# A change to a kernel

A Trainium2 kernel in raw Bass. Each change is traced through the code before it is run; then its result is given, and at the end why.

## The inputs

From the reference program:

~~~python
D_MODEL = 1024
BATCH = 1
SEQ = 256
DEPTH = 2
HEAD_DIM = 64
ATT_HEADS = D_MODEL // HEAD_DIM
ATT_WIDTH = ATT_HEADS * HEAD_DIM
ROT_DIM = HEAD_DIM // 4
ROPE_THETA = 500000.0
DILATED_PATTERNS = ((128, 1), (512, 4), (2048, 16))
MAX_REACH = 2048
Q_BLOCK = 128
SSM_WIDTH = D_MODEL // 2
SSM_GROUP = 16
SSM_GROUPS = SSM_WIDTH // SSM_GROUP
SSM_STATE = 64
POOL_WIDTH = 2 * D_MODEL
POOL_WINDOWS = (2, 4, 8, 16)
POOL_GROUP = POOL_WIDTH // len(POOL_WINDOWS)
EVEN_IN = 4 * ATT_WIDTH + 2 * SSM_WIDTH
EVEN_OUT = ATT_WIDTH + SSM_WIDTH
ODD_IN = 2 * POOL_WIDTH
N_EVEN = (DEPTH + 1) // 2
N_ODD = DEPTH // 2
RMS_EPS = 1e-6
RET_HEAD_DIM = 128
RET_WIDTH = D_MODEL // 2
RET_HEADS = RET_WIDTH // RET_HEAD_DIM
HGRN_HEAD_DIM = 128
HGRN_WIDTH = D_MODEL - RET_WIDTH
HGRN_HEADS = HGRN_WIDTH // HGRN_HEAD_DIM
MIX_WIDTH = RET_WIDTH + HGRN_WIDTH
IN_WIDTHS = [RET_WIDTH] * 4 + [HGRN_WIDTH] * 5
IN_COLS = sum(IN_WIDTHS)
RET_CHUNK = 128
HGRN_CHUNK = 64
ROPE_BASE = 10000.0
def setup_inputs(seed=0):
    out = dict(first_inputs(seed))
    for name, value in second_inputs(seed + 1).items():
        if name != "x":
            out[name + "_2"] = value
    return out
def setup_inputs(seed=0):
    import zlib
    import numpy as np
    out = dict(_drawn_inputs(seed))
    spreads = {}
    factors = {'ssm_a_re': 8.0,
     'ssm_glu_b': 5.917,
     'norm1_g_2': 2.822,
     'ret_norm_g_2': 6.363,
     'hgrn_norm_g_2': 6.573,
     'lower_bounds_2': 8.0,
     'norm2_g_2': 4.292,
     'final_norm_g_2': 2.832}
    for name, (base, spread) in spreads.items():
        noise = np.random.default_rng([zlib.crc32(name.encode()), seed]).standard_normal(out[name].shape)
        drawn = base * np.exp(spread * noise) if base else spread * noise
        out[name] = __import__('jax').numpy.asarray(drawn.astype(out[name].dtype))
    for name, factor in factors.items():
        out[name] = (out[name] * factor).astype(out[name].dtype)
    return out
~~~

## The kernel

This version passes the check below. Parts that the changes do not touch are left out, as marked.

~~~python
from contextlib import ExitStack
import math
import numpy as np
import concourse.bass as bass
from concourse import mybir
F32 = mybir.dt.float32
F32R = mybir.dt.float32r
U8 = mybir.dt.uint8
ALU = mybir.AluOpType
ACT = mybir.ActivationFunctionType
X = mybir.AxisListType.X
P = 128
S = 256
D = 1024
NT = S // P
DC = D // P
HEADS, HD = 16, 64
ROT = HD // 4
SSM_W, SSM_G, SSM_H, SSM_N = 512, 32, 16, 64
SSM_TILES = SSM_G * SSM_N // P
WINDOWS = (2, 4, 8, 16)
POOL_W = 2048
RH, RD = 4, 128
LEVELS = 8
NE, CAP, FF = 16, 32, 1024
EPS = 1e-6
RING = 6
EXTRA, EXTRA_AT = 3, 5632
WHEEL = RING + EXTRA
TURN_E = 3
SLOT = 4096
MASKED = -1e30
ROUND = 12582912.0
TURN = 6.283185
VEC = {}
_at = 0
for _name, _n in [("pre0", 8), ("pre1", 8), ("n1_0", 8), ("n1_1", 8), ("n2_0", 8), ("n2_1", 8),
                  ("n2p_0", 8), ("n2p_1", 8), ("ret_0", 4), ("hgrn_0", 4), ("ret_1", 4), ("hgrn_1", 4),
                  ("pscale", 16), ("glu_b", 4), ("ssm_d", 4), ("lb0", 4), ("lb1", 4),
# ... lines 40 to 42 left out
NVEC = _at
CON = {}
# ... lines 45 to 49 left out
NCON = _at
# ... lines 51 to 90 left out
STATE_SLOT = [0, 1] + [4 + (23 - 4) * n // (SSM_TILES - 1) for n in range(SSM_TILES)]
HEAD_STEPS = {8: (0, 1, 2, 2, 3), 9: (3, 4, 5, 7, 8), 10: (8, 9, 10, 12, 13), 11: (13, 14, 15, 17, 18)}
class Chain:
    def __init__(self, eng, sem):
        self.eng, self.sem, self.n = eng, sem, 0
    def go(self, ins):
        self.n += 1
        ins.then_inc(self.sem, 1)
    def settle(self):
        self.eng.wait_ge(self.sem, self.n)
    def link(self, ins):
        self.go(ins)
        self.settle()
def build(nc, a, out):
    with ExitStack() as ctx:
        def sb(name, shape, dt=F32):
            return ctx.enter_context(nc.sbuf_tensor(name, shape, dt))
        def sem(name):
            return ctx.enter_context(nc.semaphore(name))
        WORK = 17920
        shared = [("ring", [P, RING, SLOT]), ("xs", [P, NT, D]), ("xT", [P, DC, S]), ("work", [P, WORK])]
        with ExitStack() as names:
            ring, xs, xT, work = [names.enter_context(nc.sbuf_tensor(n, shape, F32)) for n, shape in shared]
        ring_r, xs_r, xT_r, work_r = [sb(n + "_parts", shape, F32R) for n, shape in shared]
        x = sb("x", [P, NT, D])
        row = sb("row", [P, D])
        vec = sb("vec", [P, NVEC])
        con = sb("con", [P, NCON])
        ssq = sb("ssq", [P, NT])
        std = sb("std", [P, NT])
        rstd = sb("rstd", [P, NT])
        DP = [ctx.enter_context(nc.psum_tensor(f"dense{i}", [P, 2, 512], F32)) for i in range(2)]
        WB = [ctx.enter_context(nc.psum_tensor(f"bank{i}", [P, 512], F32)) for i in range(4)]
        def vc(name, c=None):
            lo, hi = VEC[name]
            return vec[:, lo:hi] if c is None else vec[:, lo + c:lo + c + 1]
        def cn(name):
            lo, hi = CON[name]
            return con[:, lo:hi]
        ident = cn("ident")
        def area(at, pattern, **sizes):
            n = 1
            for v in sizes.values():
                n *= v
            assert at + n <= WORK, (at, n)
            return work[:, at:at + n].rearrange(pattern, **sizes)
# ... lines 137 to 190 left out
        q2 = area(Q2_AT, "p (d n) -> p d n", d=2, n=RH * S)
# ... lines 192 to 195 left out
        DEC_AT = [13312, 15360, 16384, 16896, 17152, 17280, 17344]
        decays = area(13312, "p (d h s) -> p d h s", d=2, h=RH, s=S)
        kdiag = xs[:, 0, :].rearrange("p (h s) -> p h s", h=RH)
        kmix = [xs[:, 0, :], xs[:, 1, :]]
        decay = area(Q2_AT, "p (h i n) -> p h i n", h=RH, i=NT, n=S)
        rqT = area(K2_AT, "p (h s) -> p h s", h=RH, s=S)
        rkT = area(K2_AT + 1024, "p (h s) -> p h s", h=RH, s=S)
        rsc = [area(10240 + 512 * b, "p (i n) -> p i n", i=NT, n=S) for b in range(2)]
        mix = xs
        mT = area(0, "p (c s) -> p c s", c=8, s=S)
        m_hi = work_r[:, 2048:4096].rearrange("p (c s) -> p c s", c=8)
        m_lo = work_r[:, 0:2048].rearrange("p (c s) -> p c s", c=8)
        xeT = area(0, "p (k c) -> p k c", k=DC, c=CAP)
        xe = area(256, "p (b m) -> p b m", b=2, m=P)
        wsel = area(2560, "p (i q c) -> p i q c", i=NT, q=4, c=CAP)
        csel = area(2816, "p (i c) -> p i c", i=NT, c=CAP)
        wselT = area(3072, "p (i s) -> p i s", i=NT, s=P)
        sgate = area(3328, "p (n) -> p n", n=256)
        hid = area(3584, "p (m b) -> p m b", m=P, b=2)
        hidT = area(3840, "p (b c) -> p b c", b=2, c=P)
        ye = area(4096, "p (n) -> p n", n=256)
        affT = area(4608, "p (s) -> p s", s=S)[0:NE]
        selT = area(4864, "p (s) -> p s", s=S)[0:NE]
        rankT = area(5120, "p (s) -> p s", s=S)[0:NE]
        top8 = area(5376, "p (n) -> p n", n=8)[0:NE]
        affe = area(5384, "p (i e) -> p i e", i=NT, e=NE)
        aff = area(5416, "p (i e) -> p i e", i=NT, e=NE)
        slot = area(5448, "p (i e) -> p i e", i=NT, e=NE)
        zeros = area(5504, "p (n) -> p n", n=P)
        stat = sb("stat", [P, 8, 8])
        ones = sb("ones", [P, 1])
        lbt = sb("lbt", [P, 3, RH])
        wr = sb("wr", [P, 2, DC, NE])
        masks = sb("masks", [P, LEVELS, P], U8)
        raw_masks = q_tok[:, 0, :]
        units = []
        def by_columns(w, rows, lo, n):
            return w[0:rows, lo:lo + n].rearrange("(k p) n -> p k n", p=P), rows // P, n
        def by_rows(w, k0, nk):
            return w[k0 * P:(k0 + nk) * P, :].rearrange("(k p) n -> p k n", p=P), nk, w.shape[1]
# ... lines 236 to 246 left out
        FIRST2, OUT2, MOE = [], [], []
# ... lines 248 to 253 left out
                units.append(by_rows(a["w_out_2"][l], 4 * k, 4))
            MOE.append(len(units))
            units += [None] * (6 * NE)
        landed = [sem(f"landed{i}") for i in range(RING + EXTRA)]
        unit_done = sem("unit_done")
        WHOLE = (FIRST2[1],)
        SPLIT = [u for u in range(9, len(units)) if units[u] and u not in WHOLE]
        user, place, high_place, slot_no, count_in, loads = [], [], [], [], [], [0] * (RING + EXTRA)
        for u in range(len(units)):
            extra = [(u - m) % WHEEL - 2 for m in MOE if 0 <= u - m < 6 * NE and 2 <= (u - m) % WHEEL < 2 + EXTRA]
            two = u in SPLIT and 2 * units[u][1] * units[u][2] > SLOT
            place.append(None if extra else len(user))
            high_place.append(None if extra else place[u] + two)
            slot_no.append(RING + extra[0] if extra else place[u] % RING)
            loads[slot_no[u]] += 1
            count_in.append(loads[slot_no[u]])
            user += [] if extra else [u] * (1 + two)
        POOL_LOW = [9, 10, 11, 12, 13]
        PIECES = 8
        POOL_HIGH = [11, 12]
        SCALAR_HIGH = [u for u in SPLIT if u not in POOL_HIGH]
        VECTOR_LOW = [u for u in SPLIT if u not in POOL_LOW]
        QUARTERED = [FIRST2[l] + n for l in range(2) for n in (6, 7)]
        def vector_lows(u):
            return sum(4 if v in QUARTERED else 1 for v in VECTOR_LOW if v <= u)
        def free_at(t):
            return user[t - RING] + 1 if t >= RING else None
        def slot_of(u, parts=None):
            _, k, n = units[u]
            of = lambda mem, t, at=0: mem[:, t % RING, at:at + k * n].rearrange("p (k n) -> p k n", k=k)
            if not parts:
                return of(ring, place[u])
            return of(ring_r, high_place[u], SLOT // 2 if high_place[u] == place[u] else 0), of(ring_r, place[u])
        def slot_mem(s):
            return ring[:, s, :] if s < RING else work[:, EXTRA_AT + (s - RING) * SLOT:EXTRA_AT + (s - RING + 1) * SLOT]
        hi_done = sem("hi_done")
        lo_done = sem("lo_done")
        pool_lo_done = sem("pool_lo_done")
        mix_lo_done = sem("mix_lo_done")
        g_hi_done = sem("g_hi_done")
        x_hi_done = sem("x_hi_done")
        x_lo_done = sem("x_lo_done")
        gs_lo_done = sem("gs_lo_done")
        g_lo_done = sem("g_lo_done")
# ... lines 298 to 361 left out
        lg_ps = sem("lg_ps")
# ... lines 363 to 387 left out
        LV = 3 + 2 * (LEVELS - 1)
        block = ctx.enter_context(nc.Block())
        @block.sync
        def _(sp):
            sp.dma_start(x[:], a["x"][0].rearrange("(i p) n -> p i n", p=P)).then_inc(x_in, 16)
            sp.dma_start(vec[:], a["vectors"]).then_inc(small_in, 16)
            sp.dma_start(con[:], a["constants"]).then_inc(small_in, 16)
            sp.wait_ge(x_in, 16)
            def load(u):
                src, k, n = units[u]
                if place[u] >= RING:
                    sp.wait_ge(unit_done, free_at(place[u]))
                sp.dma_start(slot_of(u), src).then_inc(landed[place[u] % RING], 16)
            for u in range(FIRST2[0]):
                load(u)
            for l in range(2):
                for u in range(FIRST2[l], MOE[l]):
                    load(u)
                halves = [a[n][l].rearrange("e (p k) n -> e p k n", k=DC) for n in ("w_gate_2", "w_up_2")]
                down = a["w_down_2"][l].rearrange("e (q p b) n -> e p q b n", p=P, b=2)
                def load_moe(e, j, turn=None):
                    u = MOE[l] + j
                    s = slot_no[u]
                    if turn is not None:
                        sp.wait_ge(unit_done, turn * (6 * TURN_E) + (u - WHEEL + 1))
                    elif j >= WHEEL:
                        sp.wait_ge(unit_done, u - WHEEL + 1)
                    elif s >= RING:
                        sp.wait_ge(gm_sb, 4 * (l + 1))
                    else:
                        sp.wait_ge(unit_done, free_at(place[u]))
                    j = j % 6
                    if j < 4:
                        src = halves[j % 2][bass.ds(e, 1), :, 4 * (j // 2):4 * (j // 2) + 4, :]
                        src, dst = src.rearrange("o p k n -> (o p) k n"), slot_mem(s).rearrange("p (k n) -> p k n", k=4)
                    else:
                        src = down[bass.ds(e, 1), :, 2 * (j - 4):2 * (j - 4) + 2, :, :]
                        src = src.rearrange("o p q b n -> (o p) q (b n)")
                        dst = slot_mem(s).rearrange("p (q n) -> p q n", q=2)
                    sp.dma_start(dst, src).then_inc(landed[s], 16)
                for j in range(6 * TURN_E):
                    load_moe(j // 6, j)
# ... lines 430 to 432 left out
                for j in range(6 * TURN_E * (NE // TURN_E), 6 * NE):
                    load_moe(j // 6, j)
            sp.wait_ge(final_done, NT)
            sp.dma_start(out.rearrange("(i p) n -> p i n", p=P), xs[:]).then_inc(out_sent, 16)
            sp.wait_ge(out_sent, 16)
        @block.gpsimd
        def _(gp):
# ... lines 440 to 474 left out
            def low_part(u):
# ... lines 476 to 479 left out
                if u in POOL_HIGH:
                    gp.wait_ge(landed[slot_no[u]], 16 * count_in[u])
                    gp.wait_ge(unit_done, free_at(high_place[u]))
                    for k, n in pieces:
                        own.go(g.tensor_copy(hi[:, k, n], full[:, k, n]))
# ... lines 485 to 535 left out
        def _(act):
# ... lines 537 to 542 left out
            def load_sqrt():
                own.link(s.activation(warm[:], eps[:], ACT.Sqrt))
            def rms(i, src):
                own.link(s.activation(xs[:, i, :], src, ACT.Square, accum_out=ssq[:, i:i + 1]))
                s.activation(std[:, i:i + 1], ssq[:, i:i + 1], ACT.Sqrt, scale=1.0 / D, bias=eps[:]).then_inc(std_ready, 1)
            def norm_between(last, k):
                load_sqrt()
                for i in range(NT):
                    if i == 0:
                        act.wait_ge(tile0_ps, k)
                    else:
                        act.wait_ge(unit_done, last + 1)
                    rms(i, DP[i][:].rearrange("p a b -> p (a b)"))
                    act.wait_ge(x_ready, 2 * (k - 1) + i + 1)
                    rms(i, x[:, i, :])
            def tok_out(u, dst, lo, scale=1.0, d=None):
                act.wait_ge(unit_done, u + 1)
                s.activation(dst[:, :, lo:lo + 512], DP[u % 2 if d is None else d][:], ACT.Copy, scale=scale).then_inc(dense_out, 1)
            def t_out(u, dst, c0, func=ACT.Copy, d=None):
                act.wait_ge(unit_done, u + 1)
                s.activation(dst[:, c0:c0 + 4, :], DP[u % 2 if d is None else d][:].rearrange("p b (c s) -> p (b c) s", c=2),
                             func).then_inc(dense_out, 1)
# ... lines 565 to 579 left out
            def sincos(i):
                act.wait_ge(frac_ready, i + 1)
                if i >= 2:
                    act.wait_ge(cs_used, i - 1)
                s.activation(cs[i % 2], frac[i % 2], ACT.Sin, scale=TURN).then_inc(cs_ready, 1)
            def exps(h):
                act.wait_ge(sc_max, 2 * h + 2)
                s.activation(esc[h % 2][:, 0:1, :], esc[h % 2][:, 0:1, :], ACT.Exp, scale=-1.0,
                             bias=nmax[:, h, 0:1], accum_out=esum[:, h, 0:1]).then_inc(sc_exp, 1)
                s.activation(esc[h % 2][:, 1:3, :], esc[h % 2][:, 1:3, :], ACT.Exp, scale=-1.0,
                             bias=nmax[:, h, 1:2], accum_out=esum[:, h, 1:2]).then_inc(sc_exp, 1)
            def high_part(u):
                act.wait_ge(landed[place[u] % RING], 16 * count_in[u])
                if high_place[u] > place[u]:
                    act.wait_ge(unit_done, free_at(high_place[u]))
                s.activation(slot_of(u, True)[0], slot_of(u), ACT.Copy).then_inc(hi_done, 1)
            t_out(0, uT, 0)
            act.wait_ge(masks_set, 1)
# ... lines 598 to 612 left out
            for b in range(8):
                act.wait_ge(qk_ps, b + 1)
                dst = (qT if b < 4 else kT)[:, 2 * (b % 4):2 * (b % 4) + 2, :]
                s.activation(dst, WB[b % 4][:].rearrange("p (c s) -> p c s", c=2), ACT.Copy).then_inc(qk_sb, 1)
            s.activation(x0_hi, xT[:], ACT.Copy).then_inc(x_hi_done, 1)
            t_out(7, gsT, 0, ACT.Silu)
            for h in range(HEAD_STEPS[8][-1] - 1):
                exps(h)
            act.wait_ge(unit_done, 9)
            for c in range(4):
                s.activation(sg[:, c, :], DP[0][:, c // 2, (c % 2) * S:(c % 2 + 1) * S], ACT.Sigmoid,
# ... lines 624 to 656 left out
            for l in range(2):
# ... lines 658 to 662 left out
                t_out(u + 1, qs, 0, ACT.Silu, d=1)
                for d in range(2):
                    high_part(u + 4 + d)
                    act.wait_ge(unit_done, u + d + 3)
                    z = DP[d][:].rearrange("p b (c s) -> p (b c) s", c=2)
                    s.activation(decays[:, 1 - d], z, ACT.Sigmoid).then_inc(dense_out, 1)
                    s.activation(k2[:, d], z, ACT.Sigmoid, scale=-1.0).then_inc(dense_out, 1)
                def mixed_keys(n):
                    half = 1 << (n - 1)
                    dims = [[WORK, P], [2 * half, RH * S // (2 * half)], [RH * S + half, 2], [1, half]]
                    act.wait_ge(lv_ready, LV * l + (2 * n if n >= 2 else 3))
                    if n >= 2:
                        act.wait_ge(lv_ps, 9 * l + n - 1)
                    s.activation(kmix[n % 2].rearrange("p (m r n) -> p m r n", r=2, n=half),
                                 bass.AP(tensor=q2.tensor, offset=K2_AT, ap=dims), ACT.Copy).then_inc(km_ready, 1)
                mixed_keys(1)
                mixed_keys(2)
                high_part(u + 6)
                tok_out(u + 4, rq_tok, 0, d=0)
# ... lines 682 to 721 left out
                with act.Fori(0, NE) as e:
                    act.wait_ge(unit_done, e * 6 + (MOE[l] + 4))
                    s.activation(sgate, WB[0][:, 0:256], ACT.Silu).then_inc(sg_sb, 1)
                    act.wait_ge(gt_ps, e + ((NE + 1) * l + 2))
                    s.activation(wselT, WB[1][:, 256:512].rearrange("p (i s) -> p i s", i=NT), ACT.Copy).then_inc(gt_sb, 1)
                    act.wait_ge(ht_ps, e + (NE * l + 1))
                    s.activation(hidT, WB[2][:, 0:256].rearrange("p (b c) -> p b c", b=2), ACT.Copy).then_inc(ht_sb, 1)
                load_sqrt()
                for i in range(NT):
# ... lines 731 to 733 left out
        def _(dve):
# ... lines 735 to 739 left out
            def inverse(i):
                count["std"] += 1
                dve.wait_ge(std_ready, count["std"])
                own.link(v.reciprocal(rstd[:, i:i + 1], std[:, i:i + 1]))
            def normalise(i):
                inverse(i)
                ts(xs[:, i, :], x[:, i, :], rstd[:, i:i + 1], None, ALU.mult).then_inc(xs_ready, 1)
            def gain_out(i, name, low=None):
                for half in range(2):
# ... lines 749 to 759 left out
                    tt(xT[:, 4 * half:4 * half + 4, i * P:(i + 1) * P],
                       WB[2 * i + half][:].rearrange("p (c s) -> p c s", c=4), g, ALU.mult).then_inc(xT_ready, 1)
            def norm_between(k, name):
                dve.wait_ge(row_in, 16 * k)
                for i in range(NT):
                    inverse(i)
                    stt(xs[:, i, :], DP[i][:].rearrange("p b n -> p (b n)"), rstd[:, i:i + 1], row[:], ALU.mult,
                        ALU.mult).then_inc(dense_out, 1)
                    dve.wait_ge(dense_out, {1: 14, 2: 24}[k] + i + 1)
                    tt(x[:, i, :], x[:, i, :], xs[:, i, :], ALU.add).then_inc(x_ready, 1)
                    dve.wait_ge(x_ready, 2 * (k - 1) + i + 1)
                    normalise(i)
                    gain_out(i, name, x_lo if k == 1 else x_lo2)
# ... lines 773 to 777 left out
            def sm(n):
                return small[:, n, :]
# ... lines 780 to 863 left out
            def spread_heads(hb):
                dve.wait_ge(pv_done, 4 * hb + 4)
                own.link(v.reciprocal(erec[:, 4 * hb:4 * hb + 4, :], esum[:, 4 * hb:4 * hb + 4, :]))
                for i in range(NT):
                    src = WB[3][:].rearrange("p (h i n) -> p i h n", h=4, i=NT)[:, i]
                    rec = erec[:, 4 * hb:4 * hb + 4, i:i + 1].to_broadcast([P, 4, HD])
                    tt(att[:, i, 256 * hb:256 * hb + 256].rearrange("p (h n) -> p h n", h=4), src, rec,
                       ALU.mult).then_inc(o_sb, 1)
# ... lines 872 to 901 left out
            def low_part(u, quarter=None):
                dve.wait_ge(hi_done, SCALAR_HIGH.index(u) + 1)
                hi, lo = slot_of(u, True)
                if quarter is None:
                    tt(lo, slot_of(u), hi.bitcast(F32), ALU.subtract).then_inc(lo_done, 1)
                    return
                k = slice(units[u][1] * quarter // 4, units[u][1] * (quarter + 1) // 4)
                tt(lo[:, k], slot_of(u)[:, k], hi[:, k].bitcast(F32), ALU.subtract).then_inc(lo_done, 1)
# ... lines 910 to 922 left out
            for g, more in enumerate(((24, 25), (), (26,), ())):
                for u in more:
                    low_part(u)
                dve.wait_ge(unit_done, 23 + g)
                d = DP[g % 2]
                for c in range(4):
# ... lines 929 to 938 left out
            for l in range(2):
# ... lines 940 to 943 left out
                for d in range(2):
# ... lines 945 to 952 left out
                    if d == 1:
                        tt(kdiag, k2[:, 0], k2[:, 1], ALU.add).then_inc(lv_ready, 1)
                    tt(q2[:, 1 - d], flat(qs), flat(decays[:, 1 - d]), ALU.mult).then_inc(lv_ready, 1)
                    if d == 0:
                        low_part(u + 4)
                def pick(n):
                    dve.wait_ge(lv_ps, 9 * l + n + 1)
                    for tl in range(NT):
                        src = WB[2 * (n % 2) + tl][:].rearrange("p (h t) -> p h t", h=RH)
                        if n == 0:
                            ins = v.tensor_copy(pairs[:, tl], src)
                        elif n == LEVELS:
                            ins = v.tensor_copy(cross[:, tl], src)
                        else:
                            m = masks[:, n:n + 1, :].to_broadcast([P, RH, P])
                            ins = v.copy_predicated(pairs[:, tl], m, src)
                        ins.then_inc(lv_sb, 1)
                view = lambda at, dims: bass.AP(tensor=q2.tensor, offset=at, ap=[[WORK, P]] + dims)
                def operands(n):
                    half = 1 << (n - 2)
                    nb = RH * S // (2 * half)
                    M, D0 = 2 * nb, DEC_AT[n - 2]
                    both = [[RH * S + half, 2], [2 * half, nb], [1, half]]
                    return (view(Q2_AT, both), view(D0 + 1, [[M - 1, 2], [2, nb], [0, half]]),
                            view(K2_AT, both), view(D0 + M + 1, [[-(M + 1), 2], [2, nb], [0, half]]))
                def lengthen_keys(n):
                    if n <= LEVELS:
                        _, _, kv, by = operands(n)
                        dve.wait_ge(km_ready, (LEVELS - 1) * l + n - 1)
                        own.settle()
                        tt(kv, kv, by, ALU.mult).then_inc(lv_ready, 1)
# ... lines 984 to 1017 left out
                def merge(k):
                    gain, gate = ((f"ret_{l}", rgT), (f"hgrn_{l}", hgT))[k]
                    for b in range(2):
                        dve.wait_ge(gm_ps, 4 * l + 2 * (1 - k) + b + 1)
                        both = slice(4 * k + 2 * b, 4 * k + 2 * b + 2)
                        for c in range(2):
                            own.go(stt(mT[:, 4 * k + 2 * b + c, :], WB[2 * (1 - k) + b][:, c * S:(c + 1) * S],
                                       vc(gain, 2 * b + c), gate[:, 2 * b + c, :], ALU.mult, ALU.mult))
                        own.settle()
                        own.link(v.tensor_copy(m_hi[:, both, :], mT[:, both, :]))
                        tt(m_lo[:, both, :], mT[:, both, :], m_hi[:, both, :].bitcast(F32), ALU.subtract).then_inc(gm_sb, 1)
# ... lines 1029 to 1038 left out
                for i in range(NT):
                    if i == 0:
                        dve.wait_ge(tile0_ps, 3 + l)
                    else:
                        dve.wait_ge(unit_done, MOE[l])
                    tt(x[:, i, :], x[:, i, :], DP[i][:].rearrange("p b n -> p (b n)"), ALU.add).then_inc(x_ready, 1)
                    gain_out(i, f"n2_{l}")
                for i in range(NT):
                    normalise(i)
                v.memset(zeros, 0.0).then_inc(zero_set, 1)
                dve.wait_ge(lg_ps, l + 1)
                own.link(v.tensor_reduce(stat[:, 4, 0:2], WB[0][:, 0:NT * NE].rearrange("p (i e) -> p i e", i=NT), X, ALU.max))
                stt(stat[:, 5, 0:2], stat[:, 4, 0:2], -1.0, rstd[:], ALU.mult, ALU.mult).then_inc(lg_max, 1)
                dve.wait_ge(lg_exp, 2 * (l + 1))
                own.link(v.reciprocal(stat[:, 6, 2:4], stat[:, 6, 0:2]))
                tt(aff, affe, stat[:, 6, 2:4].unsqueeze(2).to_broadcast([P, NT, NE]), ALU.mult).then_inc(aff_sb, 1)
                dve.wait_ge(aff_ps, l + 1)
                seen = WB[1][0:NE, 0:S]
# ... lines 1057 to 1061 left out
                own.link(v.tensor_tensor_scan(rankT, ones[0:NE].to_broadcast([NE, S]), selT, 0.0, ALU.mult, ALU.add))
                tt(rankT, rankT, selT, ALU.mult).then_inc(slot_sb, 1)
                dve.wait_ge(slot_ps, l + 1)
                v.tensor_copy(slot, WB[2][:, 0:NT * NE].rearrange("p (i e) -> p i e", i=NT)).then_inc(sel_ready, 1)
                g2 = vc(f"n2p_{l}").unsqueeze(2).to_broadcast([P, DC, CAP])
                def chosen_rows(e):
                    dve.wait_ge(ge_ps, e + ((NE + 1) * l + 2))
                    v.tensor_copy(xe.rearrange("p b m -> p (b m)"), WB[3][:, 256:512]).then_inc(ge_sb, 1)
                def expert_input(e):
                    dve.wait_ge(xe_ps, e + (NE * l + 1))
                    tt(xeT.rearrange("p (q b) c -> p b q c", b=2), WB[1][:, 0:256].rearrange("p (b q c) -> p b q c", b=2, q=4),
                       g2.rearrange("p (q b) c -> p b q c", b=2), ALU.mult).then_inc(xe_sb, 1)
                def hidden(e):
                    dve.wait_ge(sg_sb, e + (NE * l + 1))
                    tt(hid.rearrange("p m b -> p (m b)"), sgate, WB[0][:, 256:512], ALU.mult).then_inc(hid_sb, 1)
                def expert_out(e):
                    dve.wait_ge(unit_done, e * 6 + (MOE[l] + 6))
                    v.tensor_copy(ye, WB[3][:, 0:256]).then_inc(ye_sb, 1)
                def choose(e, first=False):
                    if not first:
                        dve.wait_ge(wsel_sb, e * 2 + 2 * NE * l)
                    tt(csel, slot[:, :, bass.ds(e, 1)].to_broadcast([P, NT, CAP]),
                       cn("slots").unsqueeze(1).to_broadcast([P, NT, CAP]), ALU.is_equal).then_inc(csel_sb, 1)
                dve.wait_ge(sel_ready, l + 1)
                choose(0, True)
# ... lines 1087 to 1118 left out
        def _(pe):
            mm, tr = nc.tensor.matmul, nc.tensor.transpose
            def arrived(u):
                if u in POOL_LOW:
                    pe.wait_ge(pool_lo_done, PIECES * (POOL_LOW.index(u) + 1))
                elif u in SPLIT:
                    pe.wait_ge(lo_done, vector_lows(u))
                else:
                    pe.wait_ge(landed[place[u] % RING], 16 * count_in[u])
            def ahead(slots, n):
                if n < len(slots):
                    for step in slots[n]:
                        step()
            def products(o, x_parts, y_parts, start, stop):
                mm(o, x_parts[0], y_parts[0], start=start, stop=False)
                mm(o, x_parts[0], y_parts[1], start=False, stop=False)
                return mm(o, x_parts[1], y_parts[0], start=False, stop=stop)
# ... lines 1136 to 1183 left out
            def transpose_x(i):
                count["xs"] += 1
                pe.wait_ge(xs_ready, count["xs"])
                transpose_rows(xs, i)
            def transpose_rows(rows, i):
                for half in range(2):
                    for c in range(4):
                        last = tr(WB[2 * i + half][:, c * P:(c + 1) * P],
                                  rows[:, i, (4 * half + c) * P:(4 * half + c + 1) * P], ident)
                    last.then_inc(xt_ps, 1)
            def tile_in_xT():
                count["xT"] += 2
                pe.wait_ge(xT_ready, count["xT"])
            def second_tile():
                transpose_x(1)
                tile_in_xT()
# ... lines 1200 to 1204 left out
            def bu(i):
                c, j = i // 4, i % 4
                if i >= 2:
                    pe.wait_ge(bu_used, i - 1)
                r = slice(32 * j, 32 * j + 32)
                for f in range(2):
                    last = mm(WB[i % 2][:, f * S:(f + 1) * S], bmat[r, c, f, :], uT[r, c, :], start=True, stop=True)
                last.then_inc(bu_ps, 1)
            def cy(i):
                c, j = i // 4, i % 4
                pe.wait_ge(state_ready, 2 * i + 2)
                if i == 0:
                    pe.wait_ge(ceff_ready, 1)
                if j == 0 and c >= 2:
                    pe.wait_ge(yd_ready, c - 1)
                o = WB[2 + c % 2][32 * j:32 * j + 32, 0:S]
                mm(o, ceff[:, 0, i, :], state[i % 2][:, 0, :], start=True, stop=False)
                mm(o, ceff[:, 1, i, :], state[i % 2][:, 1, :], start=False, stop=True).then_inc(y_ps, 1)
            def state_step(n):
                if n < SSM_TILES:
                    bu(n)
                if n >= 2:
                    cy(n - 2)
            def qk_transposes(b):
                src = q_tok if b < 4 else k_tok
                if b == 0:
                    pe.wait_ge(rope_done, 8)
                    pe.wait_ge(yd_ready, 4)
                if b >= 4:
                    pe.wait_ge(qk_sb, b - 3)
                for c in range(2):
                    for i in range(NT):
                        ch = 2 * (b % 4) + c
                        last = tr(WB[b % 4][:, (2 * c + i) * P:(2 * c + i + 1) * P], src[:, i, ch * P:(ch + 1) * P], ident)
                last.then_inc(qk_ps, 1)
            def head_step(h):
# ... lines 1241 to 1256 left out
                if h >= 2:
# ... lines 1258 to 1265 left out
                    mm(o[:, 1, :], e[:, 1, :], vh[:, 0, :], start=True, stop=False)
                    mm(o[:, 1, :], e[:, 2, :], vh[:, 1, :], start=False, stop=True).then_inc(pv_done, 1)
            def at(step, n):
                return lambda: step(n)
            read_out = (1, 2, 3, 4, 5, 6, 7, 8, 12, 13, 14)
# ... lines 1271 to 1340 left out
            for l in range(2):
# ... lines 1342 to 1346 left out
                def level(n):
# ... lines 1348 to 1352 left out
                    for tl in range(NT):
                        for h in range(RH):
                            o = WB[2 * (n % 2) + tl][:, h * P:(h + 1) * P]
                            here = h * S + tl * P
                            if n == 0:
                                x_, y_ = kdiag[:, h, tl * P:(tl + 1) * P], qs[:, h, tl * P:(tl + 1) * P]
                            elif n == LEVELS:
                                t = 1 - tl
                                x_, y_ = k2[:, tl, h, tl * P:(tl + 1) * P], q2[:, t, h * S + t * P:h * S + (t + 1) * P]
                            else:
                                half = 1 << (n - 1)
                                x_ = kmix[n % 2][:, here:here + P]
                                y_ = bass.AP(tensor=q2.tensor, offset=Q2_AT + here, ap=[
                                    [WORK, P], [2 * half, P // (2 * half)], [RH * S + half, 2], [1, half]])
                                o = o.rearrange("p (m r n) -> p m r n", r=2, n=half)
                            last = mm(o, x_, y_, start=True, stop=True)
                    last.then_inc(lv_ps, 1)
                def hgrn_out():
                    pe.wait_ge(lv_sb, 18 * (l + 1))
                    for j in range(NT):
                        for h in range(RH):
                            o, c = WB[2 + j][:, h * P:(h + 1) * P], slice(h * P, (h + 1) * P)
                            mm(o, pairs[:, j, h, :], v2_tok[:, j, c], start=True, stop=False)
                            last = mm(o, cross[:, 1 - j, h, :], v2_tok[:, 1 - j, c], start=False, stop=True)
                    last.then_inc(ho_ps, 1)
                def ret_transposes(w):
                    pe.wait_ge(rot_done, 8 * (l + 1))
                    if w == 1:
                        pe.wait_ge(rt_sb, 4 * l + 2)
                    for h in range(RH):
                        for i in range(NT):
                            c = (h % 2) * S + i * P
                            last = tr(WB[h // 2][:, c:c + P], (rq_tok, rk_tok)[w][:, i, h * P:(h + 1) * P], ident)
                    last.then_inc(rt_ps, 1)
                def ret_scores(h):
                    if h == 0:
                        pe.wait_ge(rt_sb, 4 * (l + 1))
                    if h >= 2:
                        pe.wait_ge(rs_sb, RH * l + h - 1)
                    for i in range(NT):
                        last = mm(WB[h % 2][:, i * S:(i + 1) * S], rkT[:, h, i * P:(i + 1) * P], rqT[:, h, :],
                                  start=True, stop=True)
                    last.then_inc(rs_ps, 1)
                def ret_out(h):
                    if h == 0:
                        pe.wait_ge(mix_tok, 4 * l + 2)
                        pe.wait_ge(dense_out, DO + 9)
                    pe.wait_ge(rs_sb, RH * l + h + 1)
                    for j in range(NT):
                        for i in range(NT):
                            last = mm(WB[2 + j][:, h * P:(h + 1) * P], rsc[h % 2][:, i, j * P:(j + 1) * P],
                                      rv_tok[:, i, h * P:(h + 1) * P], start=i == 0, stop=i == 1)
                    last.then_inc(rp_ps, 1)
                def mix_transposes(k):
                    if k == 0:
                        pe.wait_ge(mix_tok, 4 * (l + 1))
                    for b in range(2):
                        for c in range(2):
                            for i in range(NT):
                                ch = 4 * k + 2 * b + c
                                last = tr(WB[2 * (1 - k) + b][:, (2 * c + i) * P:(2 * c + i + 1) * P],
                                          mix[:, i, ch * P:(ch + 1) * P], ident)
                        last.then_inc(gm_ps, 1)
# ... lines 1416 to 1439 left out
                for i in range(NT):
# ... lines 1441 to 1443 left out
                    for k in range(DC):
                        last = mm(WB[0][:, NE * i:NE * i + NE], xT[:, k, i * P:(i + 1) * P], wr[:, l, k, :], start=k == 0,
                                  stop=k == DC - 1)
                last.then_inc(lg_ps, 1)
                pe.wait_ge(aff_sb, l + 1)
                for i in range(NT):
                    last = tr(WB[1][0:NE, i * P:(i + 1) * P], aff[:, i, :], ident)
                last.then_inc(aff_ps, 1)
                pe.wait_ge(zero_set, l + 2)
                yb = [DP[r // 2][:, r % 2, :] for r in range(4)]
                for r in range(4):
                    last = mm(yb[r], zeros, xT[:, 0:2, :].rearrange("p c s -> p (c s)"), start=True, stop=True)
                    if r >= 2:
                        last.then_inc((ge_ps, gt_ps)[r - 2], 1)
                pe.wait_ge(slot_sb, l + 1)
                for i in range(NT):
                    last = tr(WB[2][:, NE * i:NE * i + NE], rankT[:, i * P:(i + 1) * P], ident[0:NE, 0:NE])
                last.then_inc(slot_ps, 1)
                count["xs"] += NT
                def gather(e):
                    if isinstance(e, int) and e == 0:
                        pe.wait_ge(xs_ready, count["xs"])
                    pe.wait_ge(csel_sb, e + (NE * l + 1))
                    for i in range(NT):
                        for q in range(4):
                            last = mm(WB[3][32 * q:32 * q + 32, 256:512].rearrange("p (b m) -> p b m", b=2), csel[:, i, :],
                                      xs[:, i, :].rearrange("p (m q b) -> p q b m", q=4, b=2)[:, q], start=i == 0,
                                      stop=i == 1, skip_group_check=True)
                    last.then_inc(ge_ps, 1)
                def gathered(e):
                    pe.wait_ge(ge_sb, e + (NE * l + 1))
                    for b in range(2):
                        last = tr(WB[1][:, b * P:(b + 1) * P], xe[:, b, :], ident)
                    last.then_inc(xe_ps, 1)
                def expert(e, j0, turn=None, more=True):
                    one = e + (NE * l + 1)
                    def in_place(j):
                        s = slot_no[MOE[l] + j0 + j]
                        had = 16 * count_in[MOE[l] + j0 + j]
                        pe.wait_ge(landed[s], had if turn is None else turn * 32 + had)
                        return slot_mem(s)
                    pe.wait_ge(xe_sb, one)
                    for j in range(4):
                        w = in_place(j)
                        for k in range(4):
                            for q in range(4):
                                last = mm(WB[0][32 * q:32 * q + 32, 256 * (j % 2):256 * (j % 2) + 256],
                                          xeT[:, 4 * (j // 2) + k, :], w[:, k * D + 256 * q:k * D + 256 * q + 256],
                                          start=j == 0 and k == 0, stop=j >= 2 and k == 3, skip_group_check=True)
                        last.then_inc(unit_done, 1)
                    if more:
                        gather(e + 1)
# ... lines 1496 to 1506 left out
                    for j in range(2):
                        w = in_place(4 + j)
                        for qq in range(2):
                            for b in range(2):
                                q = 2 * j + qq
                                for r in range(4):
                                    at = qq * 2 * FF + b * FF + 256 * r
                                    last = mm(WB[3][32 * r:32 * r + 32, 0:256], hidT[:, b, 32 * q:32 * q + 32],
                                              w[:, at:at + 256], start=q == 0 and b == 0, stop=q == 3 and b == 1,
                                              skip_group_check=True)
                        last.then_inc(unit_done, 1)
                    pe.wait_ge(gt_sb, one)
                    if more:
# ... lines 1520 to 1534 left out
_WEIGHTS = ["x", "post_norm", "even_w_in", "ssm_glu_w", "even_w_out", "odd_w_in", "pool_w", "odd_w_out", "w_in_2",
# ... lines 1536 to 1566 left out
def kernel(**inputs):
    import concourse.bacc as _bacc
    from concourse.bass_utils import run_bass_kernel_spmd as _run
    nc = _bacc.Bacc("TRN2", target_bir_lowering=False, num_devices=1)
    arrays, args = {}, {}
    for name, v in layout(inputs).items():
        arrays[f"in_{name}"] = v
        args[name] = nc.dram_tensor(f"in_{name}", v.shape, mybir.dt.from_np(v.dtype), kind="ExternalInput").ap()
    out = nc.dram_tensor("out", (1, S, D), F32, kind="ExternalOutput").ap()
    build(nc, args, out[0])
    r = _run(nc, [arrays], core_ids=[0])
    return r.results[0]["out"]
~~~

## The check

Each version is built for the chip and then run in the instruction-level simulator with its race detector on. The run must end, and the outputs must be finite and agree with the reference within bounds. A version can fail by a data race, a semaphore race, a deadlock, NaN or inf, wrong values, a read of memory that it has not written, or a refusal by the build. The simulator fills memory that was never written with NaN and refuses most reads of bytes that still belong to an earlier tile.

## Change 1, to the kernel above

~~~diff
--- before.py
+++ after.py
@@ -25,9 +25,10 @@
 NE, CAP, FF = 16, 32, 1024
 EPS = 1e-6
 RING = 6
-EXTRA, EXTRA_AT = 3, 5632
+EXTRA, EXTRA_AT = 4, 3584
 WHEEL = RING + EXTRA
-TURN_E = 3
+TURN_E = 5
+EXTRA_OF = {2: 1, 3: 2, 8: 0, 9: 3}
 SLOT = 4096
 MASKED = -1e30
 ROUND = 12582912.0
@@ -108,10 +109,13 @@
         def sem(name):
             return ctx.enter_context(nc.semaphore(name))
         WORK = 17920
-        shared = [("ring", [P, RING, SLOT]), ("xs", [P, NT, D]), ("xT", [P, DC, S]), ("work", [P, WORK])]
+        BOARD = WORK + DC * S
+        shared = [("ring", [P, RING, SLOT]), ("xs", [P, NT, D]), ("board", [P, BOARD])]
         with ExitStack() as names:
-            ring, xs, xT, work = [names.enter_context(nc.sbuf_tensor(n, shape, F32)) for n, shape in shared]
-        ring_r, xs_r, xT_r, work_r = [sb(n + "_parts", shape, F32R) for n, shape in shared]
+            ring, xs, board = [names.enter_context(nc.sbuf_tensor(n, shape, F32)) for n, shape in shared]
+        ring_r, xs_r, board_r = [sb(n + "_parts", shape, F32R) for n, shape in shared]
+        work, work_r = board[:, 0:WORK], board_r[:, 0:WORK]
+        xT, xT_r = [b[:, WORK:BOARD].rearrange("p (c s) -> p c s", c=DC) for b in (board, board_r)]
         x = sb("x", [P, NT, D])
         row = sb("row", [P, D])
         vec = sb("vec", [P, NVEC])
@@ -205,23 +209,32 @@
         mT = area(0, "p (c s) -> p c s", c=8, s=S)
         m_hi = work_r[:, 2048:4096].rearrange("p (c s) -> p c s", c=8)
         m_lo = work_r[:, 0:2048].rearrange("p (c s) -> p c s", c=8)
-        xeT = area(0, "p (k c) -> p k c", k=DC, c=CAP)
-        xe = area(256, "p (b m) -> p b m", b=2, m=P)
-        wsel = area(2560, "p (i q c) -> p i q c", i=NT, q=4, c=CAP)
-        csel = area(2816, "p (i c) -> p i c", i=NT, c=CAP)
-        wselT = area(3072, "p (i s) -> p i s", i=NT, s=P)
-        sgate = area(3328, "p (n) -> p n", n=256)
-        hid = area(3584, "p (m b) -> p m b", m=P, b=2)
-        hidT = area(3840, "p (b c) -> p b c", b=2, c=P)
-        ye = area(4096, "p (n) -> p n", n=256)
-        affT = area(4608, "p (s) -> p s", s=S)[0:NE]
-        selT = area(4864, "p (s) -> p s", s=S)[0:NE]
-        rankT = area(5120, "p (s) -> p s", s=S)[0:NE]
-        top8 = area(5376, "p (n) -> p n", n=8)[0:NE]
-        affe = area(5384, "p (i e) -> p i e", i=NT, e=NE)
-        aff = area(5416, "p (i e) -> p i e", i=NT, e=NE)
-        slot = area(5448, "p (i e) -> p i e", i=NT, e=NE)
-        zeros = area(5504, "p (n) -> p n", n=P)
+        at = [0]
+        def next_area(pattern, **sizes):
+            here = at[0]
+            n = 1
+            for v in sizes.values():
+                n *= v
+            at[0] += n
+            assert at[0] <= EXTRA_AT
+            return area(here, pattern, **sizes)
+        xeT = next_area("p (k c) -> p k c", k=DC, c=CAP)
+        xe = next_area("p (b m) -> p b m", b=2, m=P)
+        wsel = next_area("p (i q c) -> p i q c", i=NT, q=4, c=CAP)
+        csel = next_area("p (i c) -> p i c", i=NT, c=CAP)
+        wselT = next_area("p (i s) -> p i s", i=NT, s=P)
+        sgate = next_area("p (n) -> p n", n=256)
+        hid = next_area("p (m b) -> p m b", m=P, b=2)
+        hidT = next_area("p (b c) -> p b c", b=2, c=P)
+        ye = next_area("p (n) -> p n", n=256)
+        affT = next_area("p (s) -> p s", s=S)[0:NE]
+        selT = next_area("p (s) -> p s", s=S)[0:NE]
+        rankT = next_area("p (s) -> p s", s=S)[0:NE]
+        top8 = next_area("p (n) -> p n", n=8)[0:NE]
+        affe = next_area("p (i e) -> p i e", i=NT, e=NE)
+        aff = next_area("p (i e) -> p i e", i=NT, e=NE)
+        slot = next_area("p (i e) -> p i e", i=NT, e=NE)
+        zeros = next_area("p (n) -> p n", n=P)
         stat = sb("stat", [P, 8, 8])
         ones = sb("ones", [P, 1])
         lbt = sb("lbt", [P, 3, RH])
@@ -260,7 +273,7 @@
         SPLIT = [u for u in range(9, len(units)) if units[u] and u not in WHOLE]
         user, place, high_place, slot_no, count_in, loads = [], [], [], [], [], [0] * (RING + EXTRA)
         for u in range(len(units)):
-            extra = [(u - m) % WHEEL - 2 for m in MOE if 0 <= u - m < 6 * NE and 2 <= (u - m) % WHEEL < 2 + EXTRA]
+            extra = [EXTRA_OF[(u - m) % WHEEL] for m in MOE if 0 <= u - m < 6 * NE and (u - m) % WHEEL in EXTRA_OF]
             two = u in SPLIT and 2 * units[u][1] * units[u][2] > SLOT
             place.append(None if extra else len(user))
             high_place.append(None if extra else place[u] + two)
@@ -285,7 +298,7 @@
                 return of(ring, place[u])
             return of(ring_r, high_place[u], SLOT // 2 if high_place[u] == place[u] else 0), of(ring_r, place[u])
         def slot_mem(s):
-            return ring[:, s, :] if s < RING else work[:, EXTRA_AT + (s - RING) * SLOT:EXTRA_AT + (s - RING + 1) * SLOT]
+            return ring[:, s, :] if s < RING else board[:, EXTRA_AT + (s - RING) * SLOT:EXTRA_AT + (s - RING + 1) * SLOT]
         hi_done = sem("hi_done")
         lo_done = sem("lo_done")
         pool_lo_done = sem("pool_lo_done")
@@ -412,7 +425,11 @@
                         sp.wait_ge(unit_done, turn * (6 * TURN_E) + (u - WHEEL + 1))
                     elif j >= WHEEL:
                         sp.wait_ge(unit_done, u - WHEEL + 1)
-                    elif s >= RING:
+                    elif s == RING:
+                        sp.wait_ge(unit_done, MOE[l])
+                    elif s == RING + EXTRA - 1:
+                        sp.wait_ge(lg_ps, l + 1)
+                    elif s > RING:
                         sp.wait_ge(gm_sb, 4 * (l + 1))
                     else:
                         sp.wait_ge(unit_done, free_at(place[u]))
@@ -669,7 +686,7 @@
                     s.activation(k2[:, d], z, ACT.Sigmoid, scale=-1.0).then_inc(dense_out, 1)
                 def mixed_keys(n):
                     half = 1 << (n - 1)
-                    dims = [[WORK, P], [2 * half, RH * S // (2 * half)], [RH * S + half, 2], [1, half]]
+                    dims = [[BOARD, P], [2 * half, RH * S // (2 * half)], [RH * S + half, 2], [1, half]]
                     act.wait_ge(lv_ready, LV * l + (2 * n if n >= 2 else 3))
                     if n >= 2:
                         act.wait_ge(lv_ps, 9 * l + n - 1)
@@ -967,7 +984,7 @@
                             m = masks[:, n:n + 1, :].to_broadcast([P, RH, P])
                             ins = v.copy_predicated(pairs[:, tl], m, src)
                         ins.then_inc(lv_sb, 1)
-                view = lambda at, dims: bass.AP(tensor=q2.tensor, offset=at, ap=[[WORK, P]] + dims)
+                view = lambda at, dims: bass.AP(tensor=q2.tensor, offset=at, ap=[[BOARD, P]] + dims)
                 def operands(n):
                     half = 1 << (n - 2)
                     nb = RH * S // (2 * half)
@@ -1363,7 +1380,7 @@
                                 half = 1 << (n - 1)
                                 x_ = kmix[n % 2][:, here:here + P]
                                 y_ = bass.AP(tensor=q2.tensor, offset=Q2_AT + here, ap=[
-                                    [WORK, P], [2 * half, P // (2 * half)], [RH * S + half, 2], [1, half]])
+                                    [BOARD, P], [2 * half, P // (2 * half)], [RH * S + half, 2], [1, half]])
                                 o = o.rearrange("p (m r n) -> p m r n", r=2, n=half)
                             last = mm(o, x_, y_, start=True, stop=True)
                     last.then_inc(lv_ps, 1)
@@ -1452,7 +1469,7 @@
                 pe.wait_ge(zero_set, l + 2)
                 yb = [DP[r // 2][:, r % 2, :] for r in range(4)]
                 for r in range(4):
-                    last = mm(yb[r], zeros, xT[:, 0:2, :].rearrange("p c s -> p (c s)"), start=True, stop=True)
+                    last = mm(yb[r], zeros, x[:, 0, 0:512], start=True, stop=True)
                     if r >= 2:
                         last.then_inc((ge_ps, gt_ps)[r - 2], 1)
                 pe.wait_ge(slot_sb, l + 1)
~~~

### Trace

1. The diff, in order.
 - Constants: `EXTRA, EXTRA_AT = 4, 3584`, `TURN_E = 5`, a new map `EXTRA_OF`; `WHEEL` becomes 10.
 - `xT` and `work` become views of one tensor `board` of 17920 + 2048 = 19968 columns, with an F32R twin.
 - The MoE areas are packed from 0 by `next_area`.
 - `extra` now looks up `EXTRA_OF`; `slot_mem` slices `board`.
 - `load_moe` gets first-trip waits on `unit_done` (slot 6), `lg_ps` (slot 9) and `gm_sb` (slots 7, 8).
 - Three hand-built patterns change their row step from `WORK` to `BOARD`.
 - The zeroing matmul's moving operand becomes `x[:, 0, 0:512]`.

2. Slot geometry. Slot 6 is columns 3584..7680, slot 7 is 7680..11776, slot 8 is 11776..15872, slot 9 is 15872..19968. The last ends exactly at `BOARD`, so nothing leaves the tensor; slot 9 holds the tail of `work` and all of `xT`. The total SBUF is unchanged, since 17920 + 2048 columns were there before as two tensors, and `board_r` retakes the place that the closed `names` stack held.

3. Do the hand-built patterns still address the right bytes? `work = board[:, 0:WORK]` starts at offset 0, so `offset=Q2_AT` and `offset=K2_AT` stay true, and the partition step must be one row of the tensor. The Trainium skill states that dim 0 must step exactly one row; 19968 is that row. All three printed patterns were changed. Left-out lines may hold others and are not guessed at.

4. Packed areas. Running sum: `xeT` 256, `xe` 512, `wsel` 768, `csel` 832, `wselT` 1088, `sgate` 1344, `hid` 1600, `hidT` 1856, `ye` 2112, `affT` 2368, `selT` 2624, `rankT` 2880, `top8` 2888, `affe` 2920, `aff` 2952, `slot` 2984, `zeros` 3112. That is below 3584, so the assert holds and slot 6 does not touch them.
 The areas from `affT` on now lie over `m_hi` (2048..4096), which the output products read. Can `v.memset(zeros, 0.0)` come too early? The vector queue has already passed `dve.wait_ge(unit_done, MOE[l])` for i = 1, which all units before the experts must meet. `affe` follows the `lg_max`/`lg_exp` exchange, and `affT` follows `aff_ps`; both lie behind the same wait. Ordered.

5. First-trip loads. With `EXTRA_OF`, j = 2 goes to slot 7, j = 3 to slot 8, j = 8 to slot 6, j = 9 to slot 9; j = 0, 1, 4, 5, 6, 7 use the ring.
 - Slots 7 and 8 wait for `gm_sb` 4(l+1), the wait that formerly guarded 5632..17920.
 - Slot 6 covers the upper part of `m_hi`; `sp.wait_ge(unit_done, MOE[l])` puts the DMA after the matmuls that read it.
 - Slot 9 overwrites `xT`, last read by the printed logit matmuls; `lg_ps` is incremented by the last of them, and matmuls complete in program order by the Trainium skill.
 Does this chain deadlock? `lg_ps` needs no expert weight, and the first expert unit comes after it on the tensor queue, so the sync queue always gets past j = 9.

6. The zeroing matmul. Reading `xT` there would collide with slot 9, and the new operand avoids that. `x[:, 0, :]` was written by the residual add before `normalise`, and `zero_set` is raised after those on the vector engine; `pe.wait_ge(zero_set, l + 2)` stands in front. The operand is F32 in SBUF, 512 columns, one PSUM bank: legal. Values are finite, so zeros times it give 0.

7. The wheel across turns. One turn is now 6 * 5 = 30 units over 10 slots, so each slot is loaded 30 / 10 = 3 times per turn. Formerly it was 18 units over 9 slots, 2 loads per turn. The sync side follows: `sp.wait_ge(unit_done, turn * (6 * TURN_E) + (u - WHEEL + 1))`. Each load adds 16 to `landed[s]`, so a turn adds 48.
 Does the consumer follow? The printed line in `in_place` is
 `pe.wait_ge(landed[s], had if turn is None else turn * 32 + had)`,
 and no hunk touches it. In the old code 2 * 16 = 32 was exact, which also fixes that `turn` counts whole turns. Now the factor should match 48.

8. Numbers, layer 0, slot 7 (no earlier users, so its count starts at zero). The units are j = 2, 12, 22 in turn 0, and `count_in` is 1, 2, 3; the waits 16, 32, 48 are right, since `turn * 32` adds nothing in turn 0.
 Turn 1: j = 32 is the fourth load, complete at 64. Its consumer has `had` = 16 and waits for 32 + 16 = 48. That value stood already when j = 22 landed in turn 0, so the wait passes at once.
 Middle trip, j = 42: complete at 80, waited for 64. Last turn (turn = 2), j = 62: complete at 112, waited for 64 + 16 = 80, two loads short.
 The remaining units from 90 on use static counts and are right again, too late. The bodies of the two turn loops (430 to 432 and 1520 to 1534) are left out, but with `NE // TURN_E` = 3 turns, 1 and 2 are run with `turn`.

9. Is there another order between the load of j = 32 and its matmuls? The load is issued once `unit_done` reaches the completion of unit j = 22; that orders the earlier read before the new write. The opposite edge, write before read, lies only in `landed[7]`. `xe_sb` and `gt_sb`, the other waits printed in `expert`, concern tokens, not weights. The sync queue does not feed these matmuls otherwise. So the DMA write of `board` slot 7 and the matmul's read of it are unordered; the same holds for the ring slots.

10. What follows further. A matmul running early raises `unit_done` without the load having landed, so the next load into the slot may be issued while the former is in flight, and both then raise one semaphore; the Trainium skill warns that a count shared by two flights does not say which landed. If the timing is lucky, nine units of lead may let the values come out right; the missing edge remains.

11. Weighing. The areas, slot bounds, first-trip waits and patterns hold as far as printed. The stale factor `turn * 32` is short by 16 in turn 1 and by 32 in turn 2 on every slot, on every schedule. The first thing met should be an expert matmul of turn 1 reading weights that a DMA writes with nothing between them. Wrong values and a semaphore race rank behind it. The forecast is a data race.

Verdict before the run: it fails with a data race (chance of passing: 4 in 100).

### Result

The version failed with a data race.

~~~text
RaceCondition: Single-core race (core 0)
READ(ring) without proper synchronization with prior op WRITE(ring) that updates landed3 to 240, but this READ only waited on landed3 >= 224. The prior op is SDMA packets on HWDGE queue of SP (qSPDynamicHW) engines 0,1,2,3,4,5,6,7,8,9,10,11,12,13,14,15 (#74 on engine 0).
Prior Instruction I-208 :  SP DMACopy out=[dt.float32@ring_set+12288:[[24576, 128], [1, 4096]], R64[SP_bcreg0_lo:SP_bcreg0_hi]] in=[dt.float32@in_w_gate_2_set:R[SP_tmp_206][[8192, 128], [1, 4096]], R64[SP_bcreg0_lo:SP_bcreg0_hi]] queue=qSPDynamicHW mode=Copy oob_is_err=True cce_op=AluOpType.bypass single_packet=False ant_dge_precooked=True  update:S[landed3]+=16
Current Instruction I-6145 :  PE Matmult wait:S[landed3]>=R[PE_tmp_6142] out=[dt.float32@bank0_set:[[512, 32], [1, 256]]] in=[dt.float32@ring_set+12288:[[24576, 128], [1, 256]], dt.float32@board_set:[[19968, 128], [1, 32]]] start_tensor_calc=True stop_tensor_calc=False tile_size=(128, 32) tile_position=(0, 0) 
~~~

## Trying a fix

Steps 7 and 8 found this. The read's 224 is `had` 192 plus 32 in turn 1; I-208 takes `landed3` to 240, which is 192 plus 48. The 16 missing are one load. The repair must derive the per-turn count from `TURN_E` and `WHEEL`.

~~~diff
--- before.py
+++ after.py
@@ -1498,5 +1498,5 @@
                         s = slot_no[MOE[l] + j0 + j]
                         had = 16 * count_in[MOE[l] + j0 + j]
-                        pe.wait_ge(landed[s], had if turn is None else turn * 32 + had)
+                        pe.wait_ge(landed[s], had if turn is None else turn * (16 * 6 * TURN_E // WHEEL) + had)
                         return slot_mem(s)
                     pe.wait_ge(xe_sb, one)
~~~

The factor becomes 16 * 30 // 10 = 48, so the slot 3 read waits for 240, and every other slot gains its three loads per turn as well. No wait exceeds what the sync queue issues, since a load needs only the unit ten places back. The remaining risk is a second fault that the early race hid, in layer 1 or in the left-out turn loops. The printed counts speak for a pass. Chance of passing: 88 in 100.

The patched version passed the check.

The pass confirms that the patch cures the fault: a turn now adds 48 on the waiting side, as it does on the loading side, and the factor follows `TURN_E` and `WHEEL`. It gives up no part of the change, and it adds no order beyond each slot's own load. The printed lines show no other place to mend. The run does not prove the areas or first-trip waits one by one, and the patched version was not run on a chip.

## Why change 1 failed

The deciding rule comes from the code's count, with the Trainium skill: a DMA's data has landed only at its full semaphore increment, so a wait must count every load up to the one it needs. Before the change, 18 units over 9 slots made two loads per turn, and the literal 32 was exact. The hazard is there on a chip too, since nothing else printed orders that write before the read; a matmul could take the slot's previous weights (not run).

The trace in hindsight. The forecast was right, and steps 7 and 8 decided it. The trace worked its numbers on slot 7; the message names ring slot 3, which step 9 included, with the same shortfall of 16 in turn 1. The wait on a register in the message bears out that the turn loop reaches `expert` with a turn, which step 8 inferred past left-out loop bodies. The patched version changes only this wait, so the areas, first-trip waits and patterns of steps 3 to 6 raised no complaint in that run. Step 10's double flight is a consequence of the same short wait; the repair removes it.

To carry over. When the number of slots or the length of a loop turn changes, recompute every semaphore amount per turn on the waiting side, literals included, from what one turn adds to that semaphore. For a slot's landing semaphore here, that is loads per slot per turn times 16.
